# A change to a kernel

A Trainium2 kernel in Tile. Each change is traced through the code before it is run; then its result is given, and at the end why.

## The inputs

From the reference program:

~~~python
D_MODEL = 1024
BATCH = 1
SEQ = 512
DEPTH = 1
CHUNK = 64
SUB_CHUNK = 16
HG_DK = 128
HG_HEADS = D_MODEL // HG_DK
HG_DV = D_MODEL // HG_HEADS
HG_FD = HG_HEADS * HG_DK
HG_DI = HG_HEADS * HG_DV
LB_TAIL_LOGIT = 2.0
GM_BLOCK = 128
GM_WIDTH = D_MODEL
GM_GROUPS = 8
GM_CG = GM_WIDTH // GM_GROUPS
D_FF = -(-8 * D_MODEL // (3 * 256)) * 256
IN_WIDTH = 2 * HG_FD + 2 * HG_DI + 2 * GM_WIDTH + 2 * D_MODEL
IN_SPLITS = (HG_FD, 2 * HG_FD, 2 * HG_FD + HG_DI, 2 * HG_FD + 2 * HG_DI,
             2 * HG_FD + 2 * HG_DI + GM_WIDTH, 2 * HG_FD + 2 * HG_DI + 2 * GM_WIDTH,
             2 * HG_FD + 2 * HG_DI + 2 * GM_WIDTH + D_MODEL)
DEEPNORM_ALPHA = (2.0 * DEPTH) ** 0.25
DEEPNORM_BETA = (8.0 * DEPTH) ** -0.25
LN_EPS = 1e-5
RMS_EPS = 1e-6
kernel_name = "hybrid_hgrn2_gmlp_deepnorm_adaln_block"
_first_inputs = setup_inputs
_narrow_inputs = setup_inputs
~~~

The reference program's inputs, by name, type and shape:

~~~text
x: float32 [1, 512, 1024]
c: float32 [1, 1024]
w_ada: float32 [1, 1024, 6144]
b_ada: float32 [1, 6144]
w_in: float32 [1, 1024, 8192]
b_gate: float32 [1, 2, 1024]
hgrn_lb_logits: float32 [2, 1024]
hgrn_norm_w: float32 [1, 128]
w_proj_a: float32 [1, 1024, 1024]
gmlp_ln_w: float32 [1, 1024]
gmlp_ln_b: float32 [1, 1024]
gmlp_ws: float32 [1, 8, 128, 128]
gmlp_bs: float32 [1, 8, 128]
w_proj_b: float32 [1, 1024, 1024]
w_out: float32 [1, 1024, 1024]
ln1_w: float32 [1, 1024]
ln1_b: float32 [1, 1024]
w_ffn_in: float32 [1, 1024, 5632]
w_ffn_out: float32 [1, 2816, 1024]
ln2_w: float32 [1, 1024]
ln2_b: float32 [1, 1024]
~~~

## The kernel

This version passes the check below. Parts that the changes do not touch are left out, as marked.

~~~python
from contextlib import ExitStack
import concourse.bass as bass
import concourse.tile as tile
from concourse import mybir
from concourse.masks import make_identity
F32 = mybir.dt.float32
F32R = mybir.dt.float32r
U8 = mybir.dt.uint8
AF = mybir.ActivationFunctionType
OP = mybir.AluOpType
AX = mybir.AxisListType
PSUM = bass.MemoryType.PSUM
P = 128
T = 512
NT = T // P
D = 1024
KT = D // P
NH = 8
DFF = 2816
NF = DFF // P
ALPHA = 2.0 ** 0.25
LN_EPS = 1e-5
RMS_EPS = 1e-6
LNEXP = "natural_log_exp_and_others"
SUBS = [(0, 16), (16, 32), (48, 48), (96, 64)]
SK = 160
def f32(ap):
    return ap.bitcast(F32)
class Big:
    def __init__(self, pool, n, dtype, name, tag):
        self.u = []
        self.add(pool, n, dtype, name, tag)
    def add(self, pool, n, dtype, name, tag):
        for _ in range(n // 4):
            self.u.append(pool.tile([P, 4, 512], dtype, name=f"{name}{len(self.u)}", tag=tag))
    def __getitem__(self, j):
        return self.u[j // 4][:, j % 4, :]
def body(ctx, tc, x, c, w_ada, b_ada, w_in, b_gate, lb_logits, norm_w, w_proj_a, g_ln_w, g_ln_b,
# ... lines 39 to 41 left out
    w_ada, b_ada, w_in, b_gate, norm_w = w_ada[0], b_ada[0], w_in[0], b_gate[0], norm_w[0]
    w_proj_a, g_ln_w, g_ln_b, g_ws, g_bs = w_proj_a[0], g_ln_w[0], g_ln_b[0], g_ws[0], g_bs[0]
    w_proj_b, w_out, ln1_w, ln1_b = w_proj_b[0], w_out[0], ln1_w[0], ln1_b[0]
    w_ffn_in, w_ffn_out, ln2_w, ln2_b = w_ffn_in[0], w_ffn_out[0], ln2_w[0], ln2_b[0]
    V, A, G, PE = nc.vector, nc.scalar, nc.gpsimd, nc.tensor
    cst = ctx.enter_context(tc.tile_pool(name="cst", bufs=1))
    st4 = ctx.enter_context(tc.tile_pool(name="st4", bufs=1))
    sm = ctx.enter_context(tc.tile_pool(name="sm", bufs=4))
    wp = ctx.enter_context(tc.tile_pool(name="wp", bufs=2))
    ua = ctx.enter_context(tc.tile_pool(name="ua", bufs=12))
    es_t = ExitStack()
    tmp = {"s2": es_t.enter_context(tc.tile_pool(name="st2", bufs=3)), "s4": es_t.enter_context(tc.tile_pool(name="sr", bufs=1)),
           "ada": ("adaacc", "adalo")}
    acc = ctx.enter_context(tc.tile_pool(name="acc", bufs=4, space=PSUM))
    side = ctx.enter_context(tc.tile_pool(name="side", bufs=4, space=PSUM))
    ctx.enter_context(tc.manual_schedule(engines={mybir.EngineType.PE, mybir.EngineType.SP}))
    def acc_ps():
        return acc.tile([P, 512], F32, name="acc")
    def side_ps():
        return side.tile([P, 512], F32, name="sps")
    def s2(name="s2"):
        return tmp["s2"].tile([P, 512], F32, name=name, tag="s2")
    def s4(shape, name):
        return tmp["s4"].tile(shape, F32, name=name, tag="s4")
    def ada_tile(name, dtype, i):
        if tmp["ada"] is None:
            return tmp["s2"].tile([P, 512], dtype, name=name, tag="s2")
        return tmp["s4"].tile([P, 512], dtype, name=name, tag=tmp["ada"][i], bufs=2 - i)
    def bcast_rows(dst, src_row, n):
        nc.sync.dma_start(dst, bass.AP(tensor=src_row.tensor, offset=src_row.offset, ap=[[0, P], [1, n]]))
    clock = [0]
    queued = [0]
    pending = []
    def later(n, fn):
        queued[0] += 1
        pending.append((clock[0] + n, queued[0], fn))
    def tick():
        clock[0] += 1
        run_due()
    def run_due(everything=False):
        while True:
            due = [e for e in pending if everything or e[0] <= clock[0]]
            if not due:
                return
            e = min(due, key=lambda e: e[:2])
            pending.remove(e)
            e[2]()
    class Block:
        def __init__(self, srcs, nk=8, ncol=256, pool=None, gate=None):
            self.srcs, self.nk, self.ncol, self.pool, self.gate = srcs, nk, ncol, pool, gate
            self.raw = self.hl = None
        def view(self, t):
            return t[:, 0:self.nk * self.ncol].rearrange("p (k c) -> p k c", k=self.nk)
        def load(self, nk=None):
            if self.raw is not None:
                return
            self.raw = self.view(wp.tile([P, 2048], F32, name="raw", tag="raw"))
            o = 0
            for s in self.srcs:
                n = s.shape[1]
                for k in range(0, self.nk, nk or self.nk):
                    m = nk or self.nk
                    nc.sync.dma_start(self.raw[:, k:k + m, o:o + n], s[k * P:(k + m) * P, :].rearrange("(k p) c -> p k c", p=P))
                o += n
        def split_part(self, k, n, eng=V):
            if self.hl is None:
                self.load()
                if self.pool is None:
                    self.hl = [self.view(wp.tile([P, 2048], F32R, name=m, tag=m)) for m in ("whi", "wlo")]
                else:
                    self.hl = [self.view(p.tile([P, 2048], F32R, name="wu", tag="u")) for p in self.pool()]
            hi, lo = self.hl
            if self.gate is not None:
                V.tensor_tensor(self.raw[:, k:k + n, :], self.raw[:, k:k + n, :],
                                self.gate()[:, None, :].to_broadcast([P, n, self.ncol]), OP.mult)
            A.activation(hi[:, k:k + n, :], self.raw[:, k:k + n, :], AF.Copy)
            eng.tensor_tensor(lo[:, k:k + n, :], self.raw[:, k:k + n, :], f32(hi[:, k:k + n, :]), OP.subtract)
        def split(self):
            if self.hl is None:
                n = self.nk // 2
                for k in (0, n):
                    self.split_part(k, n)
    class Factor:
        def __init__(self, w, n):
            self.w, self.n = w, n
            self.hl = None
        LOADS = {1: "11", 5: "12", 2: "21", 6: "22"}
        SUMS = {5: ("11", "12"), 6: ("11", "22"), 7: ("12", "22"), 4: ("21", "11")}
        WHERE = {1: "11", 5: "11", 2: "21", 6: "11", 7: "12", 4: "21", 3: "22"}
        def load(self):
            q = self.LOADS.get(self.n)
            if q is None or q in self.w["raw"]:
                return
            t = (wp.tile([P, 2048], F32, name="raw", tag="raw") if q[1] == "1" else
                 ua.tile([P, 2048], F32, name="rawq", tag="u")).rearrange("p (k c) -> p k c", k=4)
            self.w["raw"][q] = t
            k, c = (int(i) - 1 for i in q)
            nc.sync.dma_start(t, self.w["src"][k * 512:(k + 1) * 512, c * 512:(c + 1) * 512].rearrange("(k p) c -> p k c", p=P))
        def split(self):
            if self.hl is not None:
                return
            self.load()
            raw = self.w["raw"]
            self.hl = [wp.tile([P, 2048], F32R, name=m, tag=m).rearrange("p (k c) -> p k c", k=4) for m in ("whi", "wlo")]
            src = raw[self.WHERE[self.n]]
            for k in (0, 2):
                ks = slice(k, k + 2)
                if self.n in self.SUMS:
                    a, b = self.SUMS[self.n]
                    V.tensor_tensor(raw[a][:, ks], raw[a][:, ks], raw[b][:, ks], OP.add)
                split_act(src[:, ks], self.hl[0][:, ks], self.hl[1][:, ks])
    FACTORS = (1, 5, 2, 6, 7, 4, 3)
    def factors(wd):
        w = {"src": wd, "raw": {}}
        return [Factor(w, n) for n in FACTORS]
    blocks = []
    bpos = [0]
    def get(lag=1):
        n = bpos[0]
        bpos[0] += 1
        blocks[n].split()
        def ahead():
            if n + 1 < len(blocks):
                blocks[n + 1].split()
            if n + 2 < len(blocks):
                blocks[n + 2].load()
        later(lag, ahead) if lag else ahead()
        return blocks[n].hl
    def mm3(ps, ah, al, bh, bl, start, stop):
        PE.matmul(ps, ah, bh, start=start, stop=False)
        PE.matmul(ps, ah, bl, start=False, stop=False)
        PE.matmul(ps, al, bh, start=False, stop=stop)
    def gemm_w(ps, w, cl, ah, al, t0=0, t1=T):
        for k in range(KT):
            mm3(ps[:, t0:t1], w[0][:, k, cl], w[1][:, k, cl], ah[k][:, t0:t1], al[k][:, t0:t1], k == 0, k == KT - 1)
            if k % 4 == 3:
                tick()
    def gemm_t(ps, w, tt, ah, al, k0=0, k1=KT):
        s = slice(tt * P, tt * P + P)
        for k in range(k0, k1):
            mm3(ps, ah[k][:, s], al[k][:, s], w[0][:, k, :], w[1][:, k, :], k == 0, k == KT - 1)
        if k1 == KT:
            tick()
    SEC = {n: i * D for i, n in enumerate(["q", "f", "i", "g", "u", "v", "ga", "gb"])}
    NL = 6
    def wcols(wd, c0, n):
        return wd[:, c0:c0 + n]
    for k in range(0, KT, 2):
        blocks.append(Block([w_in[k * P:(k + 2) * P, SEC["u"]:SEC["u"] + NL * P]], 2, NL * P))
    blocks.append(Block([wcols(w_in, SEC["u"] + NL * P, 256)]))
    blocks += [Block([wcols(w_in, SEC["v"] + q * 256, 256)]) for q in range(4)]
    blocks += [Block([wcols(w_in, SEC["gb"] + q * 256, 256)]) for q in range(4)]
    blocks += [Block([wcols(w_proj_b, q * 256, 256)]) for q in range(4)]
    blocks += factors(wcols(w_in, SEC["i"], D))
    fqg = [wcols(w_in, SEC[s] + h * P, P) for h in range(NH) for s in "fqg"]
    blocks += [Block(fqg[2 * i:2 * i + 2]) for i in range(12)]
    blocks += [Block([wcols(w_in, SEC["ga"] + q * 256, 256)]) for q in range(4)]
    blocks += [Block([wcols(w_proj_a, q * 256, 256)]) for q in range(4)]
    blocks += [Block([wcols(w_out, q * 256, 256)], gate=lambda q=q: gate1[:, q * 256:(q + 1) * 256], pool=(None if q == 1 else (lambda: (ub, ua)) if q == 3 else (lambda: (ub, ub)))) for q in range(4)]
    KB = [(0, 4), (4, 4), (8, 4), (20, 2), (12, 4), (16, 4)]
    ident = cst.tile([P, P], F32, name="ident")
    make_identity(nc, ident)
    one = s2("one")[:, 0:P]
    V.memset(one, 1.0)
    ones_r = cst.tile([P, P], F32R, name="ones")
    V.tensor_copy(ones_r, one)
    ones = f32(ones_r)
    mhalf = cst.tile([P, 4], F32, name="mhalf")
    V.memset(mhalf, -0.5)
    cond = cst.tile([P, 8], F32, name="cond")
    nc.scalar.dma_start(cond, c[0].rearrange("(a p) -> p a", p=P))
    A.activation(cond, cond, AF.Silu)
    par = cst.tile([P, P], F32, name="par")
    bmod = cst.tile([P, 8, 2], F32, name="bmod")
    bmod2 = cst.tile([P, 8, 2], F32, name="bmod2")
    mod1 = cst.tile([P, 8, 2], F32, name="mod1")
    mod2 = cst.tile([P, 8, 2], F32, name="mod2")
    hbg = cst.tile([P, 17], F32, name="hbg")
    hnw = hbg[:, 16:17]
    prow = s2("prow")[:, 0:P]
    V.memset(prow, 0.0)
    R_ADA, R_BG, R_LB, R_NW = 0, 48, 64, 80
    nc.scalar.dma_start(prow[R_ADA:R_ADA + 48, :], b_ada.rearrange("(a b) -> a b", b=P))
    nc.scalar.dma_start(prow[R_BG:R_BG + 16, :], b_gate.rearrange("g (a b) -> (g a) b", b=P))
    nc.scalar.dma_start(prow[R_LB:R_LB + 16, :], lb_logits.rearrange("g (a b) -> (g a) b", b=P))
    nc.scalar.dma_start(prow[R_NW:R_NW + 1, :], norm_w.rearrange("(a b) -> a b", b=P))
    xt = [ua.tile([P, 2, D], F32, name=f"x{i}", tag="u") for i in range(2)]
    def xtile(tt):
        return xt[tt // 2][:, tt % 2, :]
    def load_x(tts):
        for tt in tts:
            nc.sync.dma_start(xtile(tt), x[tt * P:(tt + 1) * P, :])
    load_x((0, 1))
    def ln_stats(xa):
        st = sm.tile([P, 2, 6], F32, name="bst")
        for i in range(2):
            V.bn_stats(st[:, i, :], xa[:, i * 512:(i + 1) * 512])
        return ln_fin(st)[1]
    def ln_fin(st):
        mv = sm.tile([P, 2], F32, name="mv")
        V.bn_aggr(mv, st)
        rn = sm.tile([P, 2], F32, name="rn")
        V.tensor_scalar(rn[:, 0:1], mv[:, 1:2], LN_EPS, None, op0=OP.add)
        G.tensor_tensor(rn[:, 0:1], rn[:, 0:1], mhalf[:, 0:1], OP.pow)
        V.scalar_tensor_tensor(rn[:, 1:2], mv[:, 0:1], -1.0, rn[:, 0:1], op0=OP.mult, op1=OP.mult)
        return mv, rn
    def affine(xa, mv, rn, wb):
        V.scalar_tensor_tensor(xa, xa, mv[:, 0:1], wb[:, 0, :], op0=OP.subtract, op1=OP.mult)
        V.scalar_tensor_tensor(xa, xa, rn[:, 0:1], wb[:, 1, :], op0=OP.mult, op1=OP.add)
    def normalise(dst, src, rn):
        A.activation(dst, src, AF.Identity, bias=rn[:, 1:2], scale=rn[:, 0:1])
    def ada_load(src):
        n = src.shape[1]
        raw = []
        for h in range(2):
            r = ua.tile([P, 4, 512], F32, name="ada", tag="u")
            for i in range(n):
                nc.sync.dma_start(r[:, :, i * 512 // n:(i + 1) * 512 // n],
                                  src[512 * h:512 * h + 512, i, :].rearrange("(k p) c -> p k c", p=P))
            raw.append(r)
        return raw
    def ada_acc(src, run=True):
        raw = ada_load(src)
        a = ada_tile("adaacc", F32, 0)
        def step(k, act=None):
            r = raw[k // 4][:, k % 4, :]
            if act is not None:
                A.activation(act, r, AF.Copy, scale=cond[:, k:k + 1])
            elif k:
                V.scalar_tensor_tensor(a, r, cond[:, k:k + 1], a, op0=OP.mult, op1=OP.add)
            else:
                V.tensor_scalar(a, r, cond[:, k:k + 1], None, op0=OP.mult)
        if not run:
            return a, step
        for k in range(8):
            step(k)
        return a, None
    def ada_cols(k, m, b, s0, run=True):
        src = w_ada[:, s0 * D:(s0 + 2) * D].rearrange("r (s c) -> r s c", s=2)[:, :, k * P:(k + 2) * P]
        a, step = ada_acc(src, run)
        def fin(parts=None, b=b, js=(0, 1)):
            ps = side_ps().rearrange("p (o c) -> p o c", c=P)
            parts = parts or [a]
            for o, (j, i) in enumerate((j, i) for j in js for i in range(2)):
                for n, s in enumerate(parts):
                    PE.matmul(ps[:, o, :], s[:, i * 256 + j * P:i * 256 + (j + 1) * P], ones, start=n == 0, stop=n == len(parts) - 1)
            ks = slice(k + js[0], k + js[-1] + 1)
            V.tensor_tensor(m[:, ks, :], ps[:, 0:2 * len(js), 0].rearrange("p (k s) -> p k s", s=2), b[:, ks, :], OP.add)
        return fin if run else (fin, step)
    def ada_row(s0, q, g):
        a, _ = ada_acc(w_ada[:, s0 * D + q * 512:s0 * D + (q + 1) * 512].rearrange("r (s c) -> r s c", s=1))
        hi = ada_tile("adahi", F32R, 0)
        lo = ada_tile("adalo", F32R, 1)
        split_act(a, hi, lo)
        def fin():
            ps = side_ps()
            PE.matmul(ps, ones_r, hi, start=True, stop=False)
            PE.matmul(ps, ones_r, lo, start=False, stop=True)
            V.tensor_tensor(g[:, q * 512:(q + 1) * 512], g[:, q * 512:(q + 1) * 512], ps, OP.add)
        return fin
    def split_act(src, hi, lo):
        A.activation(hi, src, AF.Copy)
        V.tensor_tensor(lo, src, f32(hi), OP.subtract)
    uh = Big(ua, 8, F32R, "uh", "u")
    ul = Big(ua, 8, F32R, "ul", "u")
    es_b = ExitStack()
    ub = es_b.enter_context(tc.tile_pool(name="ub", bufs=5))
    gu = Big(ub, 8, F32, "gu", "u")
    lacc = [acc_ps() if j < 4 else side_ps() for j in range(NL)]
    tps = {}
    def warm(n):
        for _ in range(n):
            PE.matmul(lacc[NL - 1][:, 0:P], ones, ones, start=True, stop=True)
    def x_transpose(k, idle=()):
        tps[k] = side_ps()
        for tt in range(NT):
            if idle:
                warm(idle[tt])
            PE.transpose(tps[k][:, tt * P:(tt + 1) * P], xtile(tt)[:, k * P:(k + 1) * P], ident)
    def modulate(k):
        uf = s2("uf")
        A.activation(uf, tps[k], AF.Identity, bias=mod1[:, k, 0:1], scale=mod1[:, k, 1:2])
        A.activation(uh[k], uf, AF.Copy)
        V.tensor_tensor(ul[k], uf, f32(uh[k]), OP.subtract)
    def lead(k, w, half):
        js = [(lacc[j], slice(j * P, (j + 1) * P)) for j in range(half * NL // 2, (half + 1) * NL // 2)]
        wh, wl = w[0][:, k % 2, :], w[1][:, k % 2, :]
        for ps, cl in js:
            PE.matmul(ps, wh[:, cl], uh[k], start=k == 0, stop=False)
            PE.matmul(ps, wl[:, cl], uh[k], start=False, stop=False)
        for ps, cl in js:
            PE.matmul(ps, wh[:, cl], ul[k], start=False, stop=k == KT - 1)
    with tc.manual_schedule(engines={mybir.EngineType.DVE, mybir.EngineType.Activation, mybir.EngineType.Pool}):
        sts, mvs, rns = {}, {}, {}
        def x_stats(tt):
            sts[tt] = sm.tile([P, 2, 6], F32, name="bst")
            mvs[tt] = sm.tile([P, 2], F32, name="mv")
            rns[tt] = sm.tile([P, 2], F32, name="rn")
            for i in range(2):
                V.bn_stats(sts[tt][:, i, :], xtile(tt)[:, i * 512:(i + 1) * 512])
            V.bn_aggr(mvs[tt], sts[tt])
            V.tensor_scalar(rns[tt][:, 0:1], mvs[tt][:, 1:2], LN_EPS, None, op0=OP.add)
            V.tensor_scalar(rns[tt][:, 1:2], mvs[tt][:, 0:1], -1.0, None, op0=OP.mult)
            G.tensor_tensor(rns[tt][:, 0:1], rns[tt][:, 0:1], mhalf[:, 0:1], OP.pow)
            G.tensor_tensor(rns[tt][:, 1:2], rns[tt][:, 1:2], rns[tt][:, 0:1], OP.mult)
        def x_norm(tt):
            normalise(xtile(tt), xtile(tt), rns[tt])
        load_x((2, 3))
        ada = [ada_cols(0, mod1, bmod, 0, False)]
        blocks[0].load(1)
        for i in range(1, 3):
            ada.append(ada_cols(2 * i, mod1, bmod, 0, False))
            if i < 2:
                blocks[i].load()
        pps = side_ps()
        PE.transpose(pps[:, 0:P], prow, ident)
        for tt in range(NT):
# ... lines 359 to 367 left out
        def steps(p, k0, k1):
            for k in range(k0, k1):
                ada[p][1](k)
        fin, step = ada[0]
        prod = [s2("prod") for _ in range(2)]
        for k in range(8):
            step(k, prod[k - 6] if k >= 6 else None)
        blocks[0].split_part(0, 1)
        blocks[0].split_part(1, 1, G)
        x_transpose(0, (8, 6, 2, 2))
        fin(prod, js=(0,))
# ... lines 379 to 386 left out
        for p in range(KT // 2):
            k, w, nxt = 2 * p, blocks[p].hl, blocks[p + 1]
            more = k + 2 < KT
            blocks[p + 2].load()
            if p == 0:
                ada.append(ada_cols(6, mod1, bmod, 0, False))
            lead(k, w, 0)
            if more:
# ... lines 395 to 414 left out
            if more:
                x_transpose(k + 3)
        bpos[0] = KT // 2
    for j in range(NL):
        A.activation(gu[j], lacc[j], AF.Gelu)
    gate1 = st4.tile([P, D], F32, name="gate1", tag="gate")
    ada_jobs = [lambda k=k: ada_cols(k, mod2, bmod2, 3) for k in range(0, 8, 2)]
    ada_jobs += [lambda q=q: ada_row(2, q, gate1) for q in range(2)]
    def ada_next():
        if ada_jobs:
            later(4, ada_jobs.pop(0)())
    def zw(n, evac, ah=None, al=None, j0=0):
        for j in range(j0, j0 + n, 2):
            w = get()
            for i in range(2):
                ps = acc_ps()
                gemm_w(ps, w, slice(i * P, (i + 1) * P), ah or uh, al or ul)
                evac(j + i, ps)
    def zt(evac):
        for q in range(4):
            w = get()
            ada_next()
            for h in range(2):
                ps = acc_ps().rearrange("p (a b) -> p a b", a=2)
                for t in range(2):
                    gemm_t(ps[:, t, :], w, 2 * h + t, uh, ul)
                evac(h, q, ps)
    lnp = ua.tile([P, 2, D], F32, name="glnp", tag="u")
    bcast_rows(lnp[:, 0, :], g_ln_w, D)
    bcast_rows(lnp[:, 1, :], g_ln_b, D)
    bw = ua.tile([P, 2, D], F32, name="bw", tag="u")
    bsb = bw[:, 0, :].rearrange("p (g t) -> p g t", g=8)
    wT = bw[:, 1, :].rearrange("p (g t) -> p g t", g=8)
    bcast_rows(bw[:, 0, :], g_bs.rearrange("g t -> (g t)"), D)
    wst = s4([P, 8, P], "wst")
    nc.sync.dma_start(wst, g_ws.rearrange("g t s -> t g s"))
    V.memset(wst[0:64, :, 64:128], 0.0)
    bcast_rows(gate1, b_ada[2 * D:3 * D], D)
    def w_transpose():
        for h in range(2):
            ps = side_ps()
            for g in range(4):
                PE.transpose(ps[:, g * P:(g + 1) * P], wst[:, 4 * h + g, :], ident)
            V.tensor_copy(wT[:, 4 * h:4 * h + 4, :], ps.rearrange("p (g t) -> p g t", g=4))
    zw(8 - NL, lambda j, ps: A.activation(gu[j], ps, AF.Gelu), j0=NL)
    later(8, w_transpose)
    gv = [ub.tile([P, 2, D], F32, name=f"gv{i}", tag="u") for i in range(2)]
    zt(lambda h, q, ps: A.activation(gv[h][:, :, q * 256:(q + 1) * 256], ps, AF.Gelu))
    for tt in range(NT):
        va = gv[tt // 2][:, tt % 2, :]
        bst = sm.tile([P, 2, 6], F32, name="bst")
        for i in range(2):
            V.bn_stats(bst[:, i, :], va[:, i * 512:(i + 1) * 512])
        mv, rn = ln_fin(bst)
        affine(va, mv, rn, lnp)
    gmh = Big(ua, 8, F32R, "gmh", "u")
    gml = Big(ua, 8, F32R, "gml", "u")
    def spatial(g):
        ps = side_ps()
        for n in range(NT):
            PE.matmul(ps[:, n * P:(n + 1) * P], gv[n // 2][:, n % 2, g * P:(g + 1) * P], wT[:, g, :], start=True, stop=True)
        sv = s2("sv")
        V.tensor_tensor(sv.rearrange("p (n t) -> p n t", n=NT), ps.rearrange("p (n t) -> p n t", n=NT),
                        bsb[:, g:g + 1, :].to_broadcast([P, NT, P]), OP.add)
        V.tensor_tensor(sv, sv, gu[g], OP.mult)
        split_act(sv, gmh[g], gml[g])
    for g in range(8):
        later(8 + g, lambda g=g: spatial(g))
    gb = Big(ua, 8, F32, "gb", "u")
    zw(8, lambda j, ps: A.activation(gb[j], ps, AF.Tanh, bias=hbg[:, 8 + j:9 + j], scale=0.5))
    def ev_b(j, ps):
        V.scalar_tensor_tensor(gb[j], gb[j], 1.0, ps, op0=OP.add, op1=OP.mult)
    mix = {}
    def quarter(ap, i, j):
        return ap.u[j][:, :, i * 256:(i + 1) * 256]
    def mixes(pool):
        uq = {}
        def whole(i):
            t = pool.tile([P, 8, 256], F32, name="uq", tag="u")
            for j in range(2):
                uq[i, j] = t[:, 4 * j:4 * j + 4]
                V.tensor_tensor(uq[i, j], f32(quarter(uh, i, j)), f32(quarter(ul, i, j)), OP.add)
        def part(n, src):
            t = pool.tile([P, 2, 4, 256], F32R, name="mix", tag="u")
            mix[n] = [t[:, 0], t[:, 1]]
            split_act(src, *mix[n])
        def first():
            whole(1)
            uq["s"] = s4([P, 4, 256], "mixs")
            V.tensor_tensor(uq["s"], uq[1, 0], uq[1, 1], OP.subtract)
            part(5, uq["s"])
        def second():
            whole(0)
            V.tensor_tensor(uq[1, 0], uq[0, 0], uq[1, 0], OP.subtract)
            part(7, uq[1, 0])
        def third():
            V.tensor_tensor(uq[0, 0], uq["s"], uq[0, 0], OP.subtract)
            part(6, uq[0, 0])
        def fourth():
            V.tensor_tensor(uq[0, 1], uq[0, 1], uq[0, 0], OP.add)
            part(3, uq[0, 1])
        return [first, second, third, fourth]
    def zt7(dst):
        for n, (i, j) in ((1, (0, 0)), (2, (0, 1)), (4, (1, 1))):
            mix[n] = [quarter(uh, i, j), quarter(ul, i, j)]
        ps = {}
        def out(i, j, t):
            return dst(2 * i + t)[:, j * 512:(j + 1) * 512]
        for n in FACTORS:
            w = get()
            home = {1: "z", 2: "z", 5: "y", 3: "y"}.get(n, "x")
            if n in (1, 5, 6):
                ps[home] = [side_ps() if home == "y" else acc_ps() for _ in range(2)]
            for t in range(2):
                o = ps[home][t]
                s = slice(t * P, (t + 1) * P)
                ah, al = mix[n]
                for k in range(4):
                    for a, b in ((ah, w[0]), (ah, w[1]), (al, w[0])):
                        PE.matmul(o, a[:, k, s], b[:, k, :], start=n in (1, 5, 6) and k == 0 and a is ah and b is w[0],
                                  stop=n in (2, 4, 3) and k == 3 and a is al, skip_group_check=True)
                if n == 1:
                    A.activation(out(1, 0, t), o, AF.Copy)
                elif n == 2:
                    A.activation(out(0, 0, t), o, AF.Copy)
                elif n == 6:
                    V.tensor_tensor(out(0, 1, t), o, out(1, 0, t), OP.add)
                elif n == 7:
                    V.tensor_tensor(out(1, 1, t), o, out(1, 0, t), OP.add)
                    V.tensor_tensor(out(1, 1, t), ps["y"][t], out(1, 1, t), OP.subtract)
                elif n == 4:
                    V.tensor_tensor(out(1, 0, t), o, out(1, 0, t), OP.add)
                elif n == 3:
                    V.tensor_tensor(out(0, 1, t), o, out(0, 1, t), OP.subtract)
                tick()
    steps4 = mixes(ub)
    for q in range(4):
        ada_next()
        steps4[q]()
        zw(2, ev_b, gmh, gml, 2 * q)
    mb = gb
    vi = [ua.tile([P, 2, D], F32, name=f"vi{i}", tag="u") for i in range(2)]
    zt7(lambda tt: vi[tt // 2][:, tt % 2, :])
    run_due(True)
    assert not ada_jobs
    V.tensor_scalar(gate1, gate1, 0.5, None, op0=OP.mult)
    es_b.close()
    es_b = ExitStack()
    ub = es_b.enter_context(tc.tile_pool(name="ubh", bufs=1))
    ogh = Big(ua, 8, F32R, "ogh", "u")
    ogl = Big(ua, 8, F32R, "ogl", "u")
    lbc = cst.tile([P, 4, 8], F32, name="lbc")
    l01 = cst.tile([P, 5, 8], F32, name="l01")
    la, lbb = par[:, R_LB:R_LB + 8], par[:, R_LB + 8:R_LB + 16]
    tc.keep_in_program_order(V.tensor_tensor(l01[:, 0, :], la, lbb, OP.max))
    V.tensor_tensor(l01[:, 1, :], la, l01[:, 0, :], OP.subtract)
    V.tensor_tensor(l01[:, 2, :], lbb, l01[:, 0, :], OP.subtract)
    tc.keep_in_program_order(A.activation(l01[:, 1:3, :], l01[:, 1:3, :], AF.Exp))
    V.tensor_tensor(l01[:, 3, :], l01[:, 1, :], l01[:, 2, :], OP.add)
# ... lines 574 to 578 left out
    seg = ub.tile([P, T], F32, name="seg")
    V.memset(seg, 1.0)
    V.memset(seg.rearrange("p (c t) -> p c t", t=64)[:, :, 0:1], 0.0)
    mask = ub.tile([P, SK], U8, name="mask")
    io = s2("io")[:, 0:64]
    pi = cst.tile([P, 8], F32, name="pi")
    tc.keep_in_program_order(G.iota(io, pattern=[[1, 64]], base=0, channel_multiplier=0, allow_small_or_imprecise_dtypes=True))
    tc.keep_in_program_order(G.iota(pi[:, 0:1], pattern=[[0, 1]], base=0, channel_multiplier=1, allow_small_or_imprecise_dtypes=True))
    G.tensor_scalar(pi[:, 1:2], pi[:, 0:1], 64.0, -64.0, op0=OP.is_ge, op1=OP.mult)
    G.tensor_tensor(pi[:, 1:2], pi[:, 0:1], pi[:, 1:2], OP.add)
# ... lines 589 to 594 left out
    pc = ub.tile([P, NT, 64], F32, name="pc")
    pf = ub.tile([P, NT, P], F32, name="pf")
    V.memset(pc, 0.0)
    V.memset(pf, 0.0)
    def chunks(ap, n=64):
        return ap.rearrange("p (c t) -> p c t", t=n)
    def pair(ap):
        return ap.rearrange("p (t s c) -> p t s c", s=2, c=64)
    hs = [dict() for _ in range(NH)]
    def ut(d, n, bufs=1, shape=(P, T)):
        d[n] = ub.tile(list(shape), F32, name=n, tag=n, bufs=bufs)
        return d[n]
    def forget(h, ps):
        d = hs[h]
        th = s2("th")
        A.activation(th, ps, AF.Tanh, scale=0.5)
        lf = ut(d, "lf")
        A.activation(lf, th, AF.Ln, bias=lbc[:, 1, h:h + 1], scale=lbc[:, 0, h:h + 1])
        k = ut(d, "k")
        V.tensor_scalar(k, th, lbc[:, 2, h:h + 1], lbc[:, 0, h:h + 1], op0=OP.mult, op1=OP.add)
        C = ut(d, "C")
        V.tensor_tensor_scan(C, seg, lf, 0.0, OP.mult, OP.add)
        Cc = chunks(C)
        ref = sm.tile([P, 32], F32, name="ref", tag="ref", bufs=2)
# ... lines 619 to 634 left out
        dec = sm.tile([P, 8], F32, name="dec", tag="dec", bufs=2)
        V.tensor_copy(dec, chunks(e2)[:, :, 63])
        d["dv"] = dv = dec.rearrange("p (t s) -> p t s", s=2)
        d["dd"] = dd = sm.tile([P, 4], F32, name="dd", tag="dd", bufs=2)
# ... lines 639 to 642 left out
    def query(h, ps):
        d = hs[h]
        q = s2("q")
        A.activation(q, ps, AF.Tanh, scale=0.5)
        V.scalar_tensor_tensor(q, q, 1.0, ps, op0=OP.add, op1=OP.mult)
        V.tensor_tensor(d["qs"], d["qs"], q, OP.mult)
        q3 = ut(d, "q3", 1, (P, NT, 3, 64))
        V.tensor_tensor(q3[:, :, 0::2, :], pair(d["e2"]), pair(q), OP.mult)
        V.tensor_tensor(q3[:, 1:, 1, :], q3[:, 1:, 2, :], d["dv"][:, 1:, 0:1].to_broadcast([P, 3, 64]), OP.mult)
    def ogate(h, ps):
        g = ut(hs[h], "g", 2)
        A.activation(g, ps, AF.Tanh, scale=0.5)
        V.scalar_tensor_tensor(g, g, 1.0, ps, op0=OP.add, op1=OP.mult)
# ... lines 656 to 673 left out
    def key_transpose(h):
        d = hs[h]
        ktp = side_ps().rearrange("p (t s) -> p t s", t=4)
        for t in range(3):
            PE.transpose(ktp[:, t, :], d["k3"][:, t, 1:3, :].rearrange("p a b -> p (a b)"), ident)
        d["kd"] = s2("kd").rearrange("p (t s) -> p t s", t=4)
        A.activation(d["kd"][:, 0:3, :], ktp[:, 0:3, :], AF.Copy)
    def score_transpose(h):
        d = hs[h]
        ptp = side_ps().rearrange("p (t s) -> p t s", t=4)
        for t in range(NT):
            PE.transpose(ptp[:, t, :], pf[:, t, :], ident)
        d["pt"] = ut(d, "pt").rearrange("p (t s) -> p t s", t=4)
        A.activation(d["pt"], ptp, AF.Copy)
    def vh(h, t):
        return vi[t // 2][:, t % 2, h * P:(h + 1) * P]
    def state(h):
        d = hs[h]
        ups = side_ps().rearrange("p (t s) -> p t s", t=4)
        S = ut(d, "S", 1, (P, 3, P))
        for t in range(3):
            PE.matmul(ups[:, t, :], d["kd"][:, t, :], vh(h, t), start=True, stop=True)
        V.tensor_copy(S[:, 0, :], ups[:, 0, :])
        for t in range(1, 3):
            V.scalar_tensor_tensor(S[:, t, :], S[:, t - 1, :], d["dd"][:, t:t + 1], ups[:, t, :], op0=OP.mult, op1=OP.add)
    def read(h):
        d = hs[h]
        ops = side_ps().rearrange("p (t s) -> p t s", t=4)
        for t in range(NT):
            PE.matmul(ops[:, t, :], d["pt"][:, t, :], vh(h, t), start=True, stop=t == 0)
            if t:
                PE.matmul(ops[:, t, :], d["q3"][:, t, 0:2, :].rearrange("p a b -> p (a b)"), d["S"][:, t - 1, :],
                          start=False, stop=True)
        sq = s2("sq")
        A.activation(sq, ops.rearrange("p t s -> p (t s)"), AF.Square)
        ss = sm.tile([P, 4], F32, name="ss", tag="ss", bufs=2)
# ... lines 710 to 712 left out
        d["on"] = ut(d, "on").rearrange("p (t s) -> p t s", t=4)
        V.tensor_tensor(d["on"], ops, ss[:, :, None].to_broadcast([P, 4, P]), OP.mult)
    def gated(h):
        d = hs[h]
        otp = side_ps()
        for t in range(NT):
            PE.transpose(otp[:, t * P:(t + 1) * P], d["on"][:, t, :], ident)
        V.scalar_tensor_tensor(d["g"], otp, hnw, d["g"], op0=OP.mult, op1=OP.mult)
        split_act(d["g"], ogh[h], ogl[h])
    LAGS = ((3, key_transpose), (4, scores), (4, state), (6, score_transpose), (8, read), (12, gated))
    w = None
    for i in range(3 * NH):
        h = i // 3
        if i % 2 == 0:
            w = get()
        ps = acc_ps()
        gemm_w(ps, w, slice((i % 2) * P, (i % 2 + 1) * P), uh, ul)
        (forget, query, ogate)[i % 3](h, ps)
        if i % 3 == 1:
            for n, fn in LAGS:
                later(n - (2 if n > 9 and h == NH - 1 else 0), lambda h=h, fn=fn: fn(h))
    def ev_ga(j, ps):
        A.activation(ga[j], ps, AF.Tanh, bias=hbg[:, j:j + 1], scale=0.5)
    ga = Big(ua, 4, F32, "ga", "u")
    zw(4, ev_ga)
    run_due(True)
    es_b.close()
    es_t.close()
    es_b = ExitStack()
    tmp.update(s2=es_b.enter_context(tc.tile_pool(name="ft2", bufs=6)), s4=es_b.enter_context(tc.tile_pool(name="ft4", bufs=1)), ada=None)
    ub = es_b.enter_context(tc.tile_pool(name="ubf", bufs=5))
    ga.add(ub, 4, F32, "ga", "u")
    zw(4, ev_ga, j0=4)
    mh = Big(ua, 8, F32R, "mh", "u")
    ml = Big(ua, 8, F32R, "ml", "u")
    def ev_a(j, ps):
        V.scalar_tensor_tensor(ga[j], ga[j], 1.0, ps, op0=OP.add, op1=OP.mult)
        V.tensor_tensor(ga[j], ga[j], mb[j], OP.add)
        split_act(ga[j], mh[j], ml[j])
    zw(8, ev_a, ogh, ogl)
    h1 = [ua.tile([P, 2, D], F32, name=f"h1{i}", tag="u") for i in range(2)]
    def h1t(tt):
        return h1[tt // 2][:, tt % 2, :]
    for tt in range(NT):
        nc.sync.dma_start(h1t(tt), x[tt * P:(tt + 1) * P, :])
    l1 = ua.tile([P, 2, D], F32, name="l1p", tag="u")
    bcast_rows(l1[:, 0, :], ln1_w, D)
    bcast_rows(l1[:, 1, :], ln1_b, D)
    wo = [get() for q in range(4)]
    NG = NF // 2
    raws = {}
    def ffn_load(*names):
        for n in names:
            g = int(n[1:])
            raws[n] = (wp.tile([P, 2048], F32, name="raw", tag="raw") if n[0] == "a" else
                       ua.tile([P, 2048], F32, name="rawu", tag="u")).rearrange("p (k c) -> p k c", k=8)
            c0 = g * 256 + (DFF if n[0] == "b" else 0)
            nc.sync.dma_start(raws[n], wcols(w_ffn_in, c0, 256).rearrange("(k p) c -> p k c", p=P))
    ffn_load("a1", "a0")
    ufh = [ua.tile([P, 8, 256], F32, name=f"ufh{i}", tag="u") for i in range(2)]
    left = {}
    def left_tile(pool, n):
        left[n] = pool.tile([P, 2, 4, 256], F32R, name=f"left{n}", tag="u")
    def left_split(n, src, ts):
        split_act(src, left[n][:, 0, :, ts], left[n][:, 1, :, ts])
    def ahead_of_weights():
        return tc.high_priority(offset=400)
    def modulate2(tt, un):
        with ahead_of_weights():
            modulate2_first(tt, un)
        modulate2_second(tt)
    def modulate2_first(tt, un):
        h, ts = tt // 2, slice(tt % 2 * P, (tt % 2 + 1) * P)
        for hf in range(2):
            tp = side_ps().rearrange("p (k t) -> p k t", k=4)
            for k in range(4):
                kk = 4 * hf + k
                PE.transpose(tp[:, k, :], un[:, kk * P:(kk + 1) * P], ident)
            for k in range(4):
                kk = 4 * hf + k
                dst = ufh[h][:, kk, ts]
                A.activation(dst, tp[:, k, :], AF.Identity, bias=mod2[:, kk, 0:1], scale=mod2[:, kk, 1:2])
            if not h:
                if tt == 0:
                    left_tile(ua, 1 + hf)
                left_split(1 + hf, ufh[0][:, 4 * hf:4 * hf + 4, ts], ts)
    def modulate2_second(tt):
# ... lines 800 to 825 left out
        for tt in range(2):
# ... lines 827 to 829 left out
    def pre_modulate(tt):
        ht = h1t(tt)
        with ahead_of_weights():
            uns[tt] = s4([P, D], "un")
            for hf in range(2):
                sl = slice(hf * 512, (hf + 1) * 512)
                normalise(uns[tt][:, sl], ht[:, sl], rn2[tt])
    for tt in range(NT):
        ht = h1t(tt)
        bst = sm.tile([P, 2, 6], F32, name="bst")
# ... lines 840 to 853 left out
        later(mlag[tt], lambda tt=tt: modulate2(tt, uns[tt]))
    t2s = {}
    def sums(g, which, eng):
        ra, rb = raws[f"a{g}"], raws[f"b{g}"]
        if which == 1:
            ins = eng.tensor_tensor(ra[:, 0:4], ra[:, 0:4], rb[:, 0:4], OP.add)
        elif which == 2:
            t2s[g] = s4([P, 4, 256], "t2")
            ins = eng.tensor_tensor(t2s[g], ra[:, 0:4], rb[:, 4:8], OP.add)
        elif which == 3:
            ins = eng.tensor_tensor(rb[:, 0:4], rb[:, 0:4], rb[:, 4:8], OP.add)
        else:
            ins = eng.tensor_tensor(ra[:, 4:8], ra[:, 4:8], t2s[g], OP.add)
    prods = {}
    nprod = [0]
    WHERE = {1: ("a", 0), 2: ("a", 4), 3: ("b", 4), 4: ("a", 4), 5: ("a", 0), 7: ("b", 0), 9: ("b", 0)}
    def wsplit(g, n):
        s = t2s[g] if n == 6 else raws[WHERE[n][0] + str(g)][:, WHERE[n][1]:WHERE[n][1] + 4]
        if n in (9, 3) and g == 0:
            t = ua.tile([P, 2, 4, 256], F32R, name="prod0", tag="u")
        else:
            t = wp.tile([P, 2, 4, 256], F32R, name="prod", tag=("whi", "wlo")[nprod[0] % 2])
            nprod[0] += 1
        split_act(s, t[:, 0], t[:, 1])
        prods[g, n] = t
    banks = {}
    def product(g, w, a, name, first, last, side):
        if first:
            banks[g, name] = (side_ps() if side else acc_ps()).rearrange("p (a t) -> p a t", a=2)
        ps = banks[g, name]
        for i in range(2):
            cl = slice(i * P, (i + 1) * P)
            for k in range(4):
                for wi, ai in ((0, 0), (1, 0), (0, 1)):
                    st = (i, k, wi, ai)
                    PE.matmul(ps[:, i, :], w[:, wi, k, cl], a[:, ai, k, :], start=first and st == (0, 0, 0, 0),
                              stop=last and st == (1, 3, 0, 1), skip_group_check=True)
            tick()
    hid = []
    part = {}
    def half(g, h):
        return hid[g // 2][:, g % 2 * 2:g % 2 * 2 + 2, h * 256:(h + 1) * 256]
    def wide(t):
        return t.rearrange("p (a t) -> p a t", a=2)
    def collect(g, n):
        d = part.setdefault(g, {})
        ps = {k: banks.get((g, k)) for k in "xyz"}
# ... lines 901 to 917 left out
        if n == 4:
            V.tensor_tensor(d["p1"], ps["x"], d["p1"], OP.add)
            A.activation(d["p1"], d["p1"], AF.Silu)
            if g % 2 == 0:
                hid.append(ua.tile([P, 4, 512], F32, name=f"hid{g // 2}", tag="u"))
# ... lines 923 to 926 left out
    PLAIN = {("a", 0, 0): (1, 1), ("a", 0, 1): (2, 2), ("b", 0, 0): (9, 1), ("b", 0, 1): (3, 2),
             ("a", 1, 0): (1, 8), ("a", 1, 1): (2, 4), ("b", 1, 0): (9, 8), ("b", 1, 1): (3, 4)}
    def plain(c, h, kh):
        n, m = PLAIN[c, h, kh]
        product(0, prods[0, n], left[m], c + str(h), kh == 0, kh == 1, c == "b")
        if c == "b" and kh == 1:
            sa = wide(s2("sa0"))
            A.activation(sa, banks[0, f"a{h}"], AF.Silu)
            if not hid:
                hid.append(ua.tile([P, 4, 512], F32, name="hid0", tag="u"))
            V.tensor_tensor(half(0, h), banks[0, f"b{h}"], sa, OP.mult)
# ... lines 938 to 962 left out
    HOME = {1: "z", 2: "z", 6: "x", 7: "x", 4: "x", 5: "y", 3: "y"}
# ... lines 964 to 972 left out
        product(g, prods.pop((g, n)), left[n], HOME[n], n in (1, 6, 5), n in (2, 4, 3), HOME[n] == "y")
# ... lines 974 to 980 left out
    gate2 = st4.tile([P, D], F32, name="gate2", tag="gate")
    bcast_rows(gate2, b_ada[5 * D:6 * D], D)
    hsp = {}
    def hid_split(j):
        n = min(4, NF - 4 * j)
        hsp[j] = [p.tile([P, 4, 512], F32R, name="hs", tag="u") for p in ((ub, ub) if j < 2 else (ua, ub) if j == 2 else (ua, ua))]
        for i in range(0, n, 2):
            split_act(hid[j][:, i:i + 2], hsp[j][0][:, i:i + 2], hsp[j][1][:, i:i + 2])
    stf = [sm.tile([P, 2, 6], F32, name=f"stf{tt}", bufs=1) for tt in range(NT)]
    def ffn_mm(ps, w, k0, n, tt, cl=slice(0, 512)):
        s = slice(tt * P, (tt + 1) * P)
        for k in range(n):
            kk = k0 + k
            uh_, ul_ = hsp[kk // 4]
            mm3(ps[:, cl], uh_[:, kk % 4, s], ul_[:, kk % 4, s], w[0][:, k, cl], w[1][:, k, cl], kk == 0, kk == KB[-1][0] + KB[-1][1] - 1)
# ... lines 996 to 1009 left out
    for hf in range(2):
        if hf:
            l2 = ua.tile([P, 2, D], F32, name="l2p", tag="u")
            bcast_rows(l2[:, 0, :], ln2_w, D)
            bcast_rows(l2[:, 1, :], ln2_b, D)
        ps = [acc_ps() for _ in range(NT)]
# ... lines 1016 to 1029 left out
        for tt in range(NT):
# ... lines 1031 to 1034 left out
_INS = ["x", "c", "w_ada", "b_ada", "w_in", "b_gate", "hgrn_lb_logits", "hgrn_norm_w", "w_proj_a",
        "gmlp_ln_w", "gmlp_ln_b", "gmlp_ws", "gmlp_bs", "w_proj_b", "w_out", "ln1_w", "ln1_b",
        "w_ffn_in", "w_ffn_out", "ln2_w", "ln2_b"]
_OUTS = [((1, 512, 1024), "float32")]
def kernel(**inputs):
# ... lines 1040 to 1044 left out
    for name in _INS:
        a = _np.ascontiguousarray(inputs[name])
        arrays[f"in_{name}_dram"] = a
        args.append(nc.dram_tensor(f"in_{name}_dram", a.shape, mybir.dt.from_np(a.dtype), kind="ExternalInput").ap())
    for i, (shape, dtype) in enumerate(_OUTS):
        dt = mybir.dt.from_np(_np.dtype(dtype))
        args.append(nc.dram_tensor(f"out_{i}_dram", shape, dt, kind="ExternalOutput").ap())
# ... lines 1052 to 1056 left out
~~~

## The check

Each version is built for the chip and then run in the instruction-level simulator with its race detector on. The run must end, and the outputs must be finite and agree with the reference within bounds. A version can fail by a data race, a semaphore race, a deadlock, NaN or inf, wrong values, a read of memory that it has not written, or a refusal by the build. The simulator fills memory that was never written with NaN and refuses most reads of bytes that still belong to an earlier tile. Tile gives a tile its slot at its first write; tiles of one tag take their slots in the order in which the code first writes them, while other ready work may be reordered; a deadlock over slots is found when the kernel is built.

## Change 1, to the kernel above

~~~diff
--- before.py
+++ after.py
@@ -150,7 +150,7 @@
                     a, b = self.SUMS[self.n]
                     V.tensor_tensor(raw[a][:, ks], raw[a][:, ks], raw[b][:, ks], OP.add)
                 split_act(src[:, ks], self.hl[0][:, ks], self.hl[1][:, ks])
-    FACTORS = (1, 5, 2, 6, 7, 4, 3)
+    FACTORS = (1, 2, 5, 6, 7, 4, 3)
     def factors(wd):
         w = {"src": wd, "raw": {}}
         return [Factor(w, n) for n in FACTORS]
@@ -189,7 +189,7 @@
     for k in range(0, KT, 2):
         blocks.append(Block([w_in[k * P:(k + 2) * P, SEC["u"]:SEC["u"] + NL * P]], 2, NL * P))
     blocks.append(Block([wcols(w_in, SEC["u"] + NL * P, 256)]))
-    blocks += [Block([wcols(w_in, SEC["v"] + q * 256, 256)]) for q in range(4)]
+    blocks += factors(wcols(w_in, SEC["v"], D))
     blocks += [Block([wcols(w_in, SEC["gb"] + q * 256, 256)]) for q in range(4)]
     blocks += [Block([wcols(w_proj_b, q * 256, 256)]) for q in range(4)]
     blocks += factors(wcols(w_in, SEC["i"], D))
@@ -251,6 +251,7 @@
     def normalise(dst, src, rn):
         A.activation(dst, src, AF.Identity, bias=rn[:, 1:2], scale=rn[:, 0:1])
     def ada_load(src):
+        ua = ada_pool[0]
         n = src.shape[1]
         raw = []
         for h in range(2):
@@ -302,6 +303,7 @@
     def split_act(src, hi, lo):
         A.activation(hi, src, AF.Copy)
         V.tensor_tensor(lo, src, f32(hi), OP.subtract)
+    ada_pool = [ua]
     uh = Big(ua, 8, F32R, "uh", "u")
     ul = Big(ua, 8, F32R, "ul", "u")
     es_b = ExitStack()
@@ -418,11 +420,11 @@
     for j in range(NL):
         A.activation(gu[j], lacc[j], AF.Gelu)
     gate1 = st4.tile([P, D], F32, name="gate1", tag="gate")
-    ada_jobs = [lambda k=k: ada_cols(k, mod2, bmod2, 3) for k in range(0, 8, 2)]
-    ada_jobs += [lambda q=q: ada_row(2, q, gate1) for q in range(2)]
+    ada_jobs = [lambda q=q: ada_row(2, q, gate1) for q in range(2)]
+    ada_jobs += [lambda k=k: ada_cols(k, mod2, bmod2, 3) for k in range(0, 8, 2)]
     def ada_next():
         if ada_jobs:
-            later(4, ada_jobs.pop(0)())
+            later(7, ada_jobs.pop(0)())
     def zw(n, evac, ah=None, al=None, j0=0):
         for j in range(j0, j0 + n, 2):
             w = get()
@@ -430,60 +432,6 @@
                 ps = acc_ps()
                 gemm_w(ps, w, slice(i * P, (i + 1) * P), ah or uh, al or ul)
                 evac(j + i, ps)
-    def zt(evac):
-        for q in range(4):
-            w = get()
-            ada_next()
-            for h in range(2):
-                ps = acc_ps().rearrange("p (a b) -> p a b", a=2)
-                for t in range(2):
-                    gemm_t(ps[:, t, :], w, 2 * h + t, uh, ul)
-                evac(h, q, ps)
-    lnp = ua.tile([P, 2, D], F32, name="glnp", tag="u")
-    bcast_rows(lnp[:, 0, :], g_ln_w, D)
-    bcast_rows(lnp[:, 1, :], g_ln_b, D)
-    bw = ua.tile([P, 2, D], F32, name="bw", tag="u")
-    bsb = bw[:, 0, :].rearrange("p (g t) -> p g t", g=8)
-    wT = bw[:, 1, :].rearrange("p (g t) -> p g t", g=8)
-    bcast_rows(bw[:, 0, :], g_bs.rearrange("g t -> (g t)"), D)
-    wst = s4([P, 8, P], "wst")
-    nc.sync.dma_start(wst, g_ws.rearrange("g t s -> t g s"))
-    V.memset(wst[0:64, :, 64:128], 0.0)
-    bcast_rows(gate1, b_ada[2 * D:3 * D], D)
-    def w_transpose():
-        for h in range(2):
-            ps = side_ps()
-            for g in range(4):
-                PE.transpose(ps[:, g * P:(g + 1) * P], wst[:, 4 * h + g, :], ident)
-            V.tensor_copy(wT[:, 4 * h:4 * h + 4, :], ps.rearrange("p (g t) -> p g t", g=4))
-    zw(8 - NL, lambda j, ps: A.activation(gu[j], ps, AF.Gelu), j0=NL)
-    later(8, w_transpose)
-    gv = [ub.tile([P, 2, D], F32, name=f"gv{i}", tag="u") for i in range(2)]
-    zt(lambda h, q, ps: A.activation(gv[h][:, :, q * 256:(q + 1) * 256], ps, AF.Gelu))
-    for tt in range(NT):
-        va = gv[tt // 2][:, tt % 2, :]
-        bst = sm.tile([P, 2, 6], F32, name="bst")
-        for i in range(2):
-            V.bn_stats(bst[:, i, :], va[:, i * 512:(i + 1) * 512])
-        mv, rn = ln_fin(bst)
-        affine(va, mv, rn, lnp)
-    gmh = Big(ua, 8, F32R, "gmh", "u")
-    gml = Big(ua, 8, F32R, "gml", "u")
-    def spatial(g):
-        ps = side_ps()
-        for n in range(NT):
-            PE.matmul(ps[:, n * P:(n + 1) * P], gv[n // 2][:, n % 2, g * P:(g + 1) * P], wT[:, g, :], start=True, stop=True)
-        sv = s2("sv")
-        V.tensor_tensor(sv.rearrange("p (n t) -> p n t", n=NT), ps.rearrange("p (n t) -> p n t", n=NT),
-                        bsb[:, g:g + 1, :].to_broadcast([P, NT, P]), OP.add)
-        V.tensor_tensor(sv, sv, gu[g], OP.mult)
-        split_act(sv, gmh[g], gml[g])
-    for g in range(8):
-        later(8 + g, lambda g=g: spatial(g))
-    gb = Big(ua, 8, F32, "gb", "u")
-    zw(8, lambda j, ps: A.activation(gb[j], ps, AF.Tanh, bias=hbg[:, 8 + j:9 + j], scale=0.5))
-    def ev_b(j, ps):
-        V.scalar_tensor_tensor(gb[j], gb[j], 1.0, ps, op0=OP.add, op1=OP.mult)
     mix = {}
     def quarter(ap, i, j):
         return ap.u[j][:, :, i * 256:(i + 1) * 256]
@@ -514,7 +462,7 @@
             V.tensor_tensor(uq[0, 1], uq[0, 1], uq[0, 0], OP.add)
             part(3, uq[0, 1])
         return [first, second, third, fourth]
-    def zt7(dst):
+    def zt7(dst, fn=None):
         for n, (i, j) in ((1, (0, 0)), (2, (0, 1)), (4, (1, 1))):
             mix[n] = [quarter(uh, i, j), quarter(ul, i, j)]
         ps = {}
@@ -533,30 +481,83 @@
                     for a, b in ((ah, w[0]), (ah, w[1]), (al, w[0])):
                         PE.matmul(o, a[:, k, s], b[:, k, :], start=n in (1, 5, 6) and k == 0 and a is ah and b is w[0],
                                   stop=n in (2, 4, 3) and k == 3 and a is al, skip_group_check=True)
+                done = None
                 if n == 1:
                     A.activation(out(1, 0, t), o, AF.Copy)
                 elif n == 2:
-                    A.activation(out(0, 0, t), o, AF.Copy)
+                    A.activation(out(0, 0, t), o, fn or AF.Copy)
                 elif n == 6:
                     V.tensor_tensor(out(0, 1, t), o, out(1, 0, t), OP.add)
                 elif n == 7:
-                    V.tensor_tensor(out(1, 1, t), o, out(1, 0, t), OP.add)
-                    V.tensor_tensor(out(1, 1, t), ps["y"][t], out(1, 1, t), OP.subtract)
+                    done = out(1, 1, t)
+                    V.tensor_tensor(done, o, out(1, 0, t), OP.add)
+                    V.tensor_tensor(done, ps["y"][t], done, OP.subtract)
                 elif n == 4:
-                    V.tensor_tensor(out(1, 0, t), o, out(1, 0, t), OP.add)
+                    done = out(1, 0, t)
+                    V.tensor_tensor(done, o, done, OP.add)
                 elif n == 3:
-                    V.tensor_tensor(out(0, 1, t), o, out(0, 1, t), OP.subtract)
+                    done = out(0, 1, t)
+                    V.tensor_tensor(done, o, done, OP.subtract)
+                if done is not None and fn:
+                    A.activation(done, done, fn)
                 tick()
+    lnp = ua.tile([P, 2, D], F32, name="glnp", tag="u")
+    bcast_rows(lnp[:, 0, :], g_ln_w, D)
+    bcast_rows(lnp[:, 1, :], g_ln_b, D)
+    bw = ua.tile([P, 2, D], F32, name="bw", tag="u")
+    bsb = bw[:, 0, :].rearrange("p (g t) -> p g t", g=8)
+    wT = bw[:, 1, :].rearrange("p (g t) -> p g t", g=8)
+    bcast_rows(bw[:, 0, :], g_bs.rearrange("g t -> (g t)"), D)
+    wst = s4([P, 8, P], "wst")
+    nc.sync.dma_start(wst, g_ws.rearrange("g t s -> t g s"))
+    V.memset(wst[0:64, :, 64:128], 0.0)
+    bcast_rows(gate1, b_ada[2 * D:3 * D], D)
+    def w_transpose():
+        for h in range(2):
+            ps = side_ps()
+            for g in range(4):
+                PE.transpose(ps[:, g * P:(g + 1) * P], wst[:, 4 * h + g, :], ident)
+            V.tensor_copy(wT[:, 4 * h:4 * h + 4, :], ps.rearrange("p (g t) -> p g t", g=4))
+    zw(8 - NL, lambda j, ps: A.activation(gu[j], ps, AF.Gelu), j0=NL)
+    later(8, w_transpose)
+    for fn in mixes(ua):
+        fn()
+    gv = [ub.tile([P, 2, D], F32, name=f"gv{i}", tag="u") for i in range(2)]
+    zt7(lambda tt: gv[tt // 2][:, tt % 2, :], AF.Gelu)
+    for tt in (2, 3, 0, 1):
+        va = gv[tt // 2][:, tt % 2, :]
+        bst = sm.tile([P, 2, 6], F32, name="bst")
+        for i in range(2):
+            V.bn_stats(bst[:, i, :], va[:, i * 512:(i + 1) * 512])
+        mv, rn = ln_fin(bst)
+        affine(va, mv, rn, lnp)
+    gmh = Big(ua, 8, F32R, "gmh", "u")
+    gml = Big(ua, 8, F32R, "gml", "u")
+    def spatial(g):
+        ps = side_ps()
+        for n in range(NT):
+            PE.matmul(ps[:, n * P:(n + 1) * P], gv[n // 2][:, n % 2, g * P:(g + 1) * P], wT[:, g, :], start=True, stop=True)
+        sv = s2("sv")
+        V.tensor_tensor(sv.rearrange("p (n t) -> p n t", n=NT), ps.rearrange("p (n t) -> p n t", n=NT),
+                        bsb[:, g:g + 1, :].to_broadcast([P, NT, P]), OP.add)
+        V.tensor_tensor(sv, sv, gu[g], OP.mult)
+        split_act(sv, gmh[g], gml[g])
+    for g in range(8):
+        later(8 + g, lambda g=g: spatial(g))
+    gb = Big(ua, 8, F32, "gb", "u")
+    zw(8, lambda j, ps: A.activation(gb[j], ps, AF.Tanh, bias=hbg[:, 8 + j:9 + j], scale=0.5))
+    def ev_b(j, ps):
+        V.scalar_tensor_tensor(gb[j], gb[j], 1.0, ps, op0=OP.add, op1=OP.mult)
     steps4 = mixes(ub)
     for q in range(4):
-        ada_next()
+        if q % 2 == 0:
+            ada_next()
+        zw(2, ev_b, gmh, gml, 2 * q)
         steps4[q]()
-        zw(2, ev_b, gmh, gml, 2 * q)
     mb = gb
     vi = [ua.tile([P, 2, D], F32, name=f"vi{i}", tag="u") for i in range(2)]
     zt7(lambda tt: vi[tt // 2][:, tt % 2, :])
     run_due(True)
-    assert not ada_jobs
     V.tensor_scalar(gate1, gate1, 0.5, None, op0=OP.mult)
     es_b.close()
     es_b = ExitStack()
@@ -742,14 +743,21 @@
     tmp.update(s2=es_b.enter_context(tc.tile_pool(name="ft2", bufs=6)), s4=es_b.enter_context(tc.tile_pool(name="ft4", bufs=1)), ada=None)
     ub = es_b.enter_context(tc.tile_pool(name="ubf", bufs=5))
     ga.add(ub, 4, F32, "ga", "u")
-    zw(4, ev_ga, j0=4)
+    ada_pool[0] = ub
+    for q in range(2):
+        ada_next()
+        zw(2, ev_ga, j0=4 + 2 * q)
     mh = Big(ua, 8, F32R, "mh", "u")
     ml = Big(ua, 8, F32R, "ml", "u")
     def ev_a(j, ps):
         V.scalar_tensor_tensor(ga[j], ga[j], 1.0, ps, op0=OP.add, op1=OP.mult)
         V.tensor_tensor(ga[j], ga[j], mb[j], OP.add)
         split_act(ga[j], mh[j], ml[j])
-    zw(8, ev_a, ogh, ogl)
+    for q in range(4):
+        ada_next()
+        zw(2, ev_a, ogh, ogl, 2 * q)
+    assert not ada_jobs
+    ada_pool[0] = ua
     h1 = [ua.tile([P, 2, D], F32, name=f"h1{i}", tag="u") for i in range(2)]
     def h1t(tt):
         return h1[tt // 2][:, tt % 2, :]
~~~

### Trace

1. Hunks in order.
 - `FACTORS` becomes (1, 2, 5, 6, 7, 4, 3): the order of raw loads, in-place sums and products.
 - The four v blocks become seven `Factor` entries: `wp` tags raw, whi, wlo, plus two `ua` "rawq" tiles.
 - `ada_load` takes its pool from `ada_pool[0]`.
 - `ada_jobs` puts the two rows first, and the lag goes from 4 to 7.
 - `zt` is removed. `zt7` moves up and gains `fn`.
 - After `later(8, w_transpose)`, all four steps of `mixes(ua)` run at once (`ua` tag u, `sr` tag s4). `zt7` with Gelu then fills `gv`.
 - The LN loop order is (2, 3, 0, 1).
 - In the proj_b loop, `ada_next` runs for q = 0 and 2, and `steps4[q]` follows `zw`.
 - The four column jobs move into the ga and proj_a loops, loading into `ub` (`ubf`).

2. Factor order. Do the in-place sums still see the right operands? Factor 1 reads raw 11 untouched and factor 2 reads raw 21 untouched. Factor 5 does 11 += 12, factor 6 does 11 += 22, factor 7 does 12 += 22, factor 4 does 21 += 11, and factor 3 reads 22. Only factor 4 changes raw 21, and it is after factor 2 in both orders. Raw 12 is loaded by factor 5 before its own sum, and 22 by factor 6. The operands are unchanged.

3. Raw tag, two slots. Block 4 holds one. `get()` on block 4 queues `ahead`, which splits block 5 (raw 11, in block 3's old slot) and loads block 6 (raw 21, in block 4's slot, whose split is already emitted). Both are last read in factor 4's sums. At the get of factor 4, `ahead` splits factor 3 and then loads the first gb block, after those sums. No circular wait arises on this tag.

4. `zt7` banks. n = 1 opens z (two acc banks) and copies it to out(1,0). n = 2 adds to z with start False, after that copy's read, and writes out(0,0). n = 5 opens y (two side banks), and n = 6 opens x (two acc banks). The total is four acc and two side, leaving two side slots. n = 7 reads y while it holds only product 5, since 3 comes last. The clearing rule for `first_mm` is per bank in the Trainium skill's PSUM page, and each accumulator fills its own 2 KiB bank, so no start clears another's bits.

5. Gelu placement. out(1,0,t) must stay raw for n = 6 and n = 7; Gelu reaches it only through `done` at n = 4. out(0,1,t) gets Gelu at n = 3 and out(1,1,t) at n = 7, each after its last arithmetic. out(0,0,t) gets it in the evacuation. Each output is activated once.

6. `ua`, 12 slots. uh and ul take 4, and lnp and bw take 2. The mixes write six tiles: whole(1), part 5, whole(0), part 7, part 6, part 3. whole(1) ends with `part(7, uq[1, 0])` and whole(0) with `part(3, ...)`. That peaks at up to 12, then leaves 10, and rawq 12 and 22 bring it back to 12. Whether rawq fits depends only on those releases, which need the mix arithmetic to proceed. That leads to the mix's other buffer.

7. The s4 tag. `tmp["s4"]` is the pool "sr" with bufs=1, and `s4` always passes `tag="s4"`. Its tenants here are `wst = s4([P, 8, P], "wst")`, written by the DMA and the memset, and then `uq["s"] = s4([P, 4, 256], "mixs")` in `first()`. Does wst leave before mixs is written? The last readers of wst are the `PE.transpose(..., wst[:, 4 * h + g, :], ident)` calls in `w_transpose`, eight in all. In the earlier code the first `mixes` was at the proj_b loop, after 16 ticks of gb work, so those transposes were already issued. Now `later(8, w_transpose)` is followed directly by `for fn in mixes(ua): fn()`, with no tick between. The mixs write is traced before the transposes exist in the program, and it must wait for them.

8. When is `w_transpose` issued? Let the clock be c at `later(8, ...)`, making it due at c+8. `mixes` makes no tick, and neither does `get` itself. `zt7` ticks once per t, two per factor:
 - n = 1: c+1, c+2.
 - n = 2: c+3, c+4.
 - n = 5: c+5, c+6.
 - n = 6: c+7, c+8. `run_due` calls `w_transpose` here, after the matmuls of n = 6, t = 1.
 No `run_due(True)` falls between. So in PE program order the transposes stand behind all the matmuls of factors 5 and 6.

9. Can factor 5 run without mixs? `ah, al = mix[n]` with n = 5 is the tile of `part(5, uq["s"])`, which `split_act` fills from mixs. mixs is written by `V.tensor_tensor(uq["s"], uq[1, 0], uq[1, 1], OP.subtract)`. The chain is: matmul of factor 5 → part 5 → mixs write → slot of wst free → transposes of wst → matmul of factor 5, by PE order.

10. Can the PE order give way? `ctx.enter_context(tc.manual_schedule(engines={PE, SP}))` covers the whole body, so PE instructions keep the written order. Tensors of 4 KiB each in a bufs=1 tag give no second slot. Vector work may be reordered, but no reordering of it frees wst, because the holders are PE reads. Nor can mixs be written ahead of wst, as first writes of a tag follow code order. The cycle closes on every schedule.

11. Remaining places. `ada_row` twice: with lag 7 and eight ticks between q = 0 and q = 2, the first `fin` precedes the second row's hi and lo, so tags adaacc (2) and adalo (1) suffice. Both rows reach gate1 before its scaling by 0.5 after `run_due(True)`.

12. Column jobs: six jobs minus two rows leaves four, taken at ga q = 0, 1 and proj_a q = 0, 1, so the moved assert holds. The last `fin` comes seven ticks on, inside proj_a q = 2, before `modulate2` reads mod2. In `ubf` (five slots) ga takes one and each load two, freed by Vector work that waits on no later PE work. The accumulators use ft2 with six slots, with at most two live there.

13. `steps4[q]` after `zw`: part 3 is written at q = 3, before `zt7` reads it. In that second use wst is long gone from s4, so that tenant change closes.

14. Weighing. Arithmetic, banks and job counts hold in the printed lines, and the omitted ones do not touch this chain. The one fault is the single s4 slot: mixs waits for transposes placed on PE behind the products that need mixs. It is certain and independent of timing, and the expectation is that the build's slot scheduling finds the cycle before any value is computed.

Verdict before the run: it deadlocks (chance of passing: 3 in 100).

### Result

The version deadlocked.

~~~text
DeadlockException: Deadlock detected!
Tile mixs_643 (needed by I-644, InstTensorTensor from kernel.py::452) is waiting for a slot of tag 's4' of pool 'sr' (bufs=1); all of that tag's slots are held by wst_576.
If the tiles on a line above must be live at the same time, raise bufs= for their tag or give some of them another tag.
  line 1060, in kernel: with tile.TileContext(nc) as tc, ExitStack() as ctx:
~~~

## Trying a fix

Steps 7 to 10 found this fault: `mixs_643`, needed by I-644, waits for the one slot of tag 's4' in pool 'sr' (bufs=1), held by `wst_576`. A repair must put the transposes ahead of the `mixs` write and the products.

~~~diff
--- before.py
+++ after.py
@@ -520,5 +520,5 @@
             V.tensor_copy(wT[:, 4 * h:4 * h + 4, :], ps.rearrange("p (g t) -> p g t", g=4))
     zw(8 - NL, lambda j, ps: A.activation(gu[j], ps, AF.Gelu), j0=NL)
-    later(8, w_transpose)
+    w_transpose()
     for fn in mixes(ua):
         fn()
~~~

All eight transposes now stand on PE before factor 1; they need only `ident`, the earlier `wst` load and two side banks, so `wst` leaves without any product. The new risk is what the deadlock hid: `ua` reaches 4 + 2 + 6 = 12 during the mixes and 4 + 2 + 4 + 2 = 12 with both rawq tiles, with no spare slot. Both totals fit and the releases need no later PE work, but left-out lines and the moved column jobs leave some doubt. Chance of passing: 88 in 100.

The patched version passed the check.

The run confirms the order, and the patch cures the fault for the check; the patched version was not run on a chip. It gives up the 8-tick deferral. Two wordings in the try are wrong: "must", since a second slot or separate tag for `mixs` would also break the cycle if memory allows, and "need only", since `V.memset(wst[0:64, :, 64:128], 0.0)` must finish too. The slot totals were not tested alone.

## Why change 1 failed

The deciding rule, from the code and the message, is that a bufs=1 slot passes on only once its holder's writers and readers have run; here those readers stood later in a fixed queue than work needing the new tile.

Before the change, `zt` alone made 16 ticks, so the transposes due after 8 were issued inside it. Its products read `uh` and `ul` and no mix, and the first `mixes` came after the gb work as well.

On a chip. The build stops while the instructions are being ordered, so no program exists and nothing reaches a chip.

The trace in hindsight. The forecast of a deadlock was right, and steps 7 to 10 decided it. Step 7's "after 16 ticks of gb work" recounts correctly, with 16 more from `zt` before them. Step 3 is wrong in one detail: raw 21 is last read not in factor 4's sums but in its `split_act`, which reads `src` after the sum; that split too is emitted before the first gb load, so the step's conclusion stands. The deadlock finding did not rest on left-out lines. The failing build computed nothing, so the doubts on factor order, banks, Gelu placement, `ua` slots and moved ada jobs (steps 2 to 6 and 11 to 13) are settled for the check only by the patched version, which keeps all of that code.

To carry over. When a change moves the first write of a tile ahead of the last reads of the tiles that hold all the slots of its tag, or moves those reads behind it, find those readers and count the ticks to any that are deferred by `later`. If for every holder they land on a fixed-order queue behind work that needs the new tile, no slot ever frees; with bufs=1 one such holder is enough.
